# A change to a kernel

A Trainium2 kernel in raw Bass. Each change is traced through the code before it is run; then its result is given, and at the end why.

## The inputs

From the reference program:

~~~python
D_MODEL = 1024
BATCH = 1
SEQ = 512
DEPTH = 2
DEC_BATCH = 8
DEC_SEQ = 4
PAST_LEN = 4096
PAGE_SIZE = 128
N_MIXERS = 2
N_LRU = (DEPTH + 1) // 2
N_GDN = DEPTH // 2
CONV_W = 4
LRU_WIDTH = D_MODEL
LRU_BLOCKS = 4
LRU_BW = LRU_WIDTH // LRU_BLOCKS
LRU_C = 8.0
GDN_HEADS = 8
GDN_DK = 128
GDN_DV = 128
GDN_QK = GDN_HEADS * GDN_DK
GDN_VW = GDN_HEADS * GDN_DV
GDN_CONV_DIM = 2 * GDN_QK + GDN_VW
GDN_IN_DIM = GDN_CONV_DIM + GDN_VW + 2 * GDN_HEADS
GDN_CHUNK = 64
MEM_LEN = 256
XA_HEADS = 4
XA_HD = D_MODEL // XA_HEADS
D_FF = 3 * D_MODEL
N_EXPERTS = 8
TOP_K = 2
D_FF_EXPERT = D_FF // 2
DN_ALPHA = (2 * DEPTH) ** 0.25
DN_BETA = (8 * DEPTH) ** -0.25
LN_EPS = 1e-5
RMS_EPS = 1e-6
kernel_name = "hybrid_rglru_gdn_memxattn_decode_step"
~~~

The reference program's inputs, by name, type and shape:

~~~text
x_prompt: float32 [1, 512, 1024]
x_sample: float32 [8, 4, 1024]
mem_prompt: float32 [1, 256, 1024]
state_lru_h: float32 [1, 8, 1024]
state_lru_conv: float32 [1, 8, 3, 1024]
state_gdn_s: float32 [1, 8, 8, 128, 128]
state_gdn_conv: float32 [1, 8, 3, 3072]
cache_mem_k: float32 [2, 8, 256, 4, 256]
cache_mem_v: float32 [2, 8, 256, 4, 256]
ln_g: float32 [2, 3, 1024]
ln_b: float32 [2, 3, 1024]
xa_wq: float32 [2, 1024, 1024]
xa_wk: float32 [2, 1024, 1024]
xa_wv: float32 [2, 1024, 1024]
xa_wo: float32 [2, 1024, 1024]
lru_w_in: float32 [1, 1024, 2048]
lru_conv_w: float32 [1, 4, 1024]
lru_conv_b: float32 [1, 1024]
lru_gate_w: float32 [1, 4, 256, 512]
lru_gate_b: float32 [1, 4, 512]
lru_lambda: float32 [1, 1024]
lru_w_out: float32 [1, 1024, 1024]
gdn_w_in: float32 [1, 1024, 4112]
gdn_conv_w: float32 [1, 4, 3072]
gdn_a_log: float32 [1, 8]
gdn_dt_bias: float32 [1, 8]
gdn_norm_g: float32 [1, 128]
gdn_w_out: float32 [1, 1024, 1024]
ffn_w_gu: float32 [1, 1024, 6144]
ffn_w_down: float32 [1, 3072, 1024]
moe_router: float32 [1, 1024, 8]
moe_w_gu: float32 [1, 8, 1024, 3072]
moe_w_down: float32 [1, 8, 1536, 1024]
~~~

## The kernel

This version passes the check below. Parts that the changes do not touch are left out, as marked.

~~~python
import concourse.bass as bass
from concourse import mybir
from contextlib import ExitStack
P = 128
D, KT = 1024, 8
TP, NB, TS = 512, 8, 4
NS = NB * TS
T = TP + NS
HT = T // 2
CW, HIST = 4, 3
EXTP = HIST + TP
SEG = HIST + TS
EXT = EXTP + NB * SEG
# ... lines 14 to 16 left out
GH, C, NC = 8, 128, 4
NT = NC + 1
# ... lines 19 to 21 left out
LEVELS = 7
# ... lines 23 to 78 left out
    start, before = chain.base + chain.k, chain.total
# ... lines 80 to 93 left out
def trunk(nc, I, O):
    F, R = mybir.dt.float32, mybir.dt.float32r
    ALU, ACT, AX = mybir.AluOpType, mybir.ActivationFunctionType, mybir.AxisListType
    MUL, ADD, SUB = ALU.mult, ALU.add, ALU.subtract
    ds = bass.ds
    with ExitStack() as ctx:
# ... lines 100 to 105 left out
        flat = lambda v: v.rearrange("p a b -> p (a b)")
# ... lines 107 to 120 left out
        ps = ctx.enter_context(nc.psum_tensor("ps", [P, 8, 512], F))
# ... lines 122 to 146 left out
        ident, ones = tc("ident"), tc("ones")
# ... lines 148 to 154 left out
        dve_chain, act_chain = sem("dve_chain"), sem("act_chain")
# ... lines 156 to 199 left out
        d_row, d_hist, d_s0, d_ext, d_z, d_conv, d_silu, d_cso = (
            sem("d_row"), sem("d_hist"), sem("d_s0"), sem("d_ext"), sem("d_z"), sem("d_conv"), sem("d_silu"),
# ... lines 202 to 209 left out
        d_vn, d_vne, d_o, d_s, d_oe = sem("d_vn"), sem("d_vne"), sem("d_o"), sem("d_s"), sem("d_oe")
        d_svt, d_svte, d_svn, d_svne, d_so, d_sds, d_ssn, d_kdm = (
            sem("d_svt"), sem("d_svte"), sem("d_svn"), sem("d_svne"), sem("d_so"), sem("d_sds"), sem("d_ssn"),
# ... lines 213 to 247 left out
        tk = carve(room=WORK - KT * MEM)
# ... lines 249 to 252 left out
        L_h0 = tk(2, NB)
        L_sp = tk(6, KT)
        L_cst, L_hst = tk(KT, HIST + NB * HIST), tk(KT, 1 + NB)
        A_mem = work[:, WORK - KT * MEM:WORK].rearrange("p (a b) -> p a b", b=MEM)
        tk = carve()
# ... lines 258 to 263 left out
        A_p, A_pt = tk(4, MEM), tk(MT, TP)
        A_own = tk(KT, NB * NS)
        A_diag = A_own.rearrange("p g (b c) -> p g b c", b=NB)
        A_st = flat(A_pt).rearrange("p (a b) -> p a b", b=MEM)
# ... lines 268 to 270 left out
        own = bass.AP(A_own.tensor, A_own.offset, [A_own.ap[0], [NB * NS, KT], [NS + TS, NB], [1, TS]])
        crossed = ps[:, 3, 0:2 * P].rearrange("p (a h t) -> p h a t", a=2, h=XH)
        high, low = (v[:, :, TP:T].rearrange("p (h a) t -> p h a t", a=2) for v in (xh, xl))
        tk = carve()
# ... lines 275 to 289 left out
        tk = carve(moe_h, 2 * FT * T)
        T_x, M_in, M_y = tk(NT, D), [tk(2, D), tk(2, D)], tk(2, D)
        M_s, M_yt = tk(2, CMAX), tk(2, CMAX)
        tk = carve(moe_x, 2 * KT * T)
        Y_in = [(tk(D), tk(D)) for _ in range(NC)] + [(M_in[0][:, 0, :], M_in[0][:, 1, :])]
        tk = carve()
        G_eg, G_vb, G_dt, G_at = tk(2, T), [tk(NT, P) for _ in range(2)], [tk(NC, P) for _ in range(2)], [tk(NC, P) for _ in range(2)]
        G_u, G_bl, G_pt = [tk(NC, P) for _ in range(2)], tk(NC, P), tk(NC, P)
        G_ext, G_acc, G_ot = tk(3, EXT), tk(EXT), tk(T)
# ... lines 299 to 305 stand in the diff
        G_s = tk(2, P)
        G_s0, G_kdm = tk(NB, P), tk(NB, P)
        tk = carve(flat(x), KT * T)
        G_qkv = [tk(3, T) for _ in range(2)]
        G_z = [tk(T), tk(T), z2]
# ... lines 311 to 318 stand in the diff
        B_r = [tk(T) for _ in range(10)]
        nc_block = ctx.enter_context(nc.Block())
        @nc_block.sync
        def _(sp):
            def load(t, offset, shift, lo=0, hi=RAW):
                for j in range(lo, hi):
                    if offset is None:
                        ge(sp, w_used, t * RAW + (j + 1 - RAW))
                    else:
                        ge(sp, w_split, t * RAW + (j + 1 - RAW - offset))
# ... lines 329 to 375 left out
        def _(pool):
            nc.gpsimd.memset(flat(lnsq)[:, 0:D], 0.0).then_inc(zeroed, 1)
            pool.wait_ge(ld_tab, 16)
            one_col = tc("ones", 0, 1).to_broadcast((P, KT * P // PIECES))
            def split(t, first, offset):
                for j in range(RAW):
# ... lines 382 to 384 left out
                    for q in range(PIECES):
                        k0, k1 = q * KT // PIECES, (q + 1) * KT // PIECES
                        nc.gpsimd.tensor_tensor(flat(h1[:, k0:k1]), flat(r1[:, k0:k1]), one_col, MUL).then_inc(pool_hi, 1)
                    for q in range(PIECES):
                        k0, k1 = q * KT // PIECES, (q + 1) * KT // PIECES
                        pool.wait_ge(pool_hi, PIECES * t * RAW + (PIECES * (j - offset) + q + 1))
                        low = nc.gpsimd.tensor_tensor(flat(l1[:, k0:k1]), flat(r1[:, k0:k1]), flat(h1[:, k0:k1]).bitcast(F), SUB)
                    low.then_inc(w_split, 1)
            def turns(slot, n, first, offset):
                t0 = slot // RAW
                split(t0, first, offset)
                if n > RAW:
                    with pool.Fori(t0 + 1, t0 + n // RAW) as t:
                        split(t, 0, offset)
# ... lines 399 to 409 left out
            with pool.Else():
                pool.wait_ge(zero_st, 16 * ZEROS)
                pool.wait_ge(r_dve, SLOTTED)
                for tt in range(NT):
                    n = P if tt < NC else NS
                    pool.wait_ge(t_h, NT + tt + 1)
                    for m in range(2):
                        nc.gpsimd.indirect_dma_start(
                            out=rows_x, out_offset=bass.IndirectOffsetOnAxis(ap=R_slot[0:n, m, tt:tt + 1], axis=0),
# ... lines 419 to 438 left out
                for tt in range(NT):
                    n = P if tt < NC else NS
                    for m in range(2):
                        nc.gpsimd.indirect_dma_start(
                            out=Y_in[tt][m][0:n, :], out_offset=None, in_=rows_y,
                            in_offset=bass.IndirectOffsetOnAxis(ap=R_slot[0:n, m, tt:tt + 1], axis=0)).then_inc(c_in_y[tt], 16)
            pool.end_ifs()
        @nc_block.tensor
        def _(pe):
# ... lines 448 to 554 left out
            def attention(l):
# ... lines 556 to 586 left out
                for h in range(XH):
# ... lines 588 to 622 left out
                    if h == 1:
                        pe.wait_ge(ss_dve, 4 * l + S_PROB)
                        for mt in range(MT):
                            last = nc.tensor.transpose(ps[:, 3, mt * P:(mt + 1) * P], A_sp[:, mt * P:(mt + 1) * P], ident)
# ... lines 627 to 630 left out
            def experts(n, slot, direct, e0, first_ln):
                def one(e):
                    e36, e12, e8 = e * 36 + slot, (e + e0) * FT, (e + e0) * KT
                    def up(g):
                        opening = isinstance(g, int) and isinstance(e, int) and e == 0
                        if opening:
# ... lines 637 to 642 left out
                            for steps in pairs:
                                for _ in steps:
# ... lines 645 to 736 left out
            for _ in range(5):
# ... lines 738 to 745 left out
            for _ in first:
                pass
            pe.wait_ge(b_dve, ROWED)
            for tt in range(NT):
                n = P if tt < NC else NS
                for r in range(4):
                    last = nc.tensor.transpose(ps[0:n, 4, (tt * 4 + r) * GH:(tt * 4 + r + 1) * GH],
                                               B_r[r][0:GH, tt * P:tt * P + n], ident[0:GH, 0:GH])
# ... lines 754 to 764 left out
            def turn_kv(h):
# ... lines 766 to 768 left out
                for j in range(2):
                    for c in range(NC):
                        nc.tensor.transpose(ps[:, 2 + j, c * P:(c + 1) * P], G_qkv[h % 2][:, 1 + j, c * P:(c + 1) * P], ident)
                    last = nc.tensor.transpose(ps[0:NS, 7, j * P:(j + 1) * P], G_qkv[h % 2][:, 1 + j, TP:T], ident)
                    last.then_inc(d_tm, 1)
            def gram(h):
                pe.wait_ge(d_tma, 3 * h + 3)
                qkv = G_qkv[h % 2]
                for j in range(2):
                    for c in range(NC):
                        mm(ps[:, 2 + j, c * P:(c + 1) * P], qkv[:, 1, c * P:(c + 1) * P],
                           qkv[:, 1 - j, c * P:(c + 1) * P], start=True, stop=True)
                    last = mm(ps[0:NS, 7, 256 + j * NS:256 + (j + 1) * NS], qkv[:, 1, TP:T], qkv[:, 1 - j, TP:T], start=True, stop=True)
                    last.then_inc(d_kk, 1)
            def out_length(h):
                pe.wait_ge(d_osq, h + 1)
                if h + 1 < GH:
                    pe.wait_ge(d_ssn, h + 1)
                else:
                    pe.wait_ge(d_s, GH * NC)
# ... lines 789 to 810 stand in the diff
                    pe.wait_ge(d_at, h + 2)
                for b in range(NB):
                    last = mm(ps[:, 2 + b // 4, (b % 4) * P:(b % 4 + 1) * P], G_kdm[0:NS, b, :], G_svn[0:NS, :],
                              start=True, stop=True)
                last.then_inc(d_sds, 1)
            def head(h):
                following = project(h + 2) if h + 2 < GH else iter(())
                p = h % 2
                def fill(n):
                    for _ in range(n):
                        next(following, None)
                pe.wait_ge(d_bl, h + 1)
                ge(pe, d_oe, h)
                for c in range(NC):
                    nc.tensor.transpose(ps[:, 5, c * P:(c + 1) * P], G_bl[:, c, :], ident)
                nc.tensor.transpose(ps[0:NS, 7, 320:320 + NS], G_sbl[0:NS, :], ident[0:NS, 0:NS]).then_inc(d_pt, 1)
                fill(2)
                for v in range(1, LEVELS):
                    small = v < SLEVELS
                    pe.wait_ge(d_tt, h * (LEVELS - 1) + v)
                    if v == 1:
                        ge(pe, d_s, h * NC)
                    for c in range(NC):
                        last = mm(ps[:, 4, c * P:(c + 1) * P], G_dt[p][:, c, :], G_t[:, c, :], start=True, stop=True)
                    if small:
                        last = mm(ps[0:NS, 7, 352:352 + NS], G_sdt[0:NS, p, :], G_st[0:NS, :], start=True, stop=True)
# ... lines 837 to 846 left out
                    pe.wait_ge(d_pte, h * (LEVELS - 1) + v)
                    pe.wait_ge(d_ute, h * LEVELS + v)
                    if v < LEVELS - 1:
# ... lines 850 to 855 left out
                    if small:
                        last = mm(ps[0:NS, 7, 384:384 + NS], G_spt[0:NS, :], G_su[0:NS, p, :], start=True, stop=True)
# ... lines 858 to 861 left out
                pe.wait_ge(d_ute, h * LEVELS + LEVELS)
                for c in range(NC):
                    mm(ps[:, 4, c * P:(c + 1) * P], G_kb[p][:, c, :], G_u[p][:, c, :], start=True, stop=True)
                last = mm(ps[:, 5, 0:NS], G_kb[p][0:NS, NC, :], G_su[0:NS, p, :], start=True, stop=True)
                last.then_inc(d_wt, 1)
                fill(1)
                pe.wait_ge(d_wte, h + 1)
                pe.wait_ge(d_qg, h + 1)
                for c in range(NC):
                    if c:
                        pe.wait_ge(d_s, h * NC + c)
                    last = mm(ps[:, 6, c * P:(c + 1) * P], G_u[p][:, c, :], G_vb[p][:, c, :], start=True, stop=(c == 0))
                    if c:
# ... lines 875 to 883 stand in the diff
                        sample_state(h)
                    fill(1)
                    pe.wait_ge(d_vne, h * NC + (c + 1))
                    last = mm(ps[:, 4, c * P:(c + 1) * P], G_kd[p][:, c, :], G_vn[:, c % 2, :], start=True, stop=True)
                    last.then_inc(d_o, 1)
                    if c == 0 and h + 1 < GH:
                        pe.wait_ge(d_at, h + 2)
                    last = mm(ps[:, 7, c * P:(c + 1) * P], G_vn[:, c % 2, :], G_at[p][:, c, :], start=True, stop=(c == 0))
                    if c:
                        last = mm(ps[:, 7, c * P:(c + 1) * P], G_s[:, (c + 1) % 2, :], G_qg[:, c * P:(c + 1) * P], start=False, stop=True)
                last.then_inc(d_so, 1)
                fill(100)
            for v in range(1, LEVELS):
                last = nc.tensor.transpose(ps[:, 5 + v // 4, (v % 4) * P:(v % 4 + 1) * P], tc("levels", v * P, (v + 1) * P), ident)
            last.then_inc(b_pe, 1)
            following = project(1)
            def fill(n):
                for _ in range(n):
# ... lines 902 to 919 left out
            def turn_tokens(lo, hi):
                for i in range(lo, hi):
# ... lines 922 to 925 left out
                    for k in range(4):
                        last = nc.tensor.transpose(ps[0:w, TBANK[i], k * P:(k + 1) * P], x[:, 4 * hf + k, tt * P:tt * P + w], ident)
# ... lines 928 to 946 left out
            def expert_rows(r):
# ... lines 948 to 951 left out
                for k in range(KT):
                    o = (k % 2) * CMAX
                    last = nc.tensor.transpose(ps[:, 4 + k // 2, o:o + P], M_in[r % 2][:, 0, k * P:(k + 1) * P], ident)
                    if c > P:
                        last = nc.tensor.transpose(ps[:, 4 + k // 2, o + c - P:o + c], M_in[r % 2][:, 1, k * P:(k + 1) * P], ident)
                last.then_inc(m_x, 1)
            def turn(r, d):
# ... lines 959 to 962 left out
                elif d == 0 and r + 1 < NE:
                    pe.wait_ge(m_xe, KT // 2 * (r + 2))
                last = nc.tensor.transpose(ps[:, 4 + d % 2, 0:P], M_yt[:, d % 2, 0:P], ident)
                if c > P:
                    last = nc.tensor.transpose(ps[:, 4 + d % 2, P:2 * P], M_yt[:, d % 2, c - P:c], ident)
# ... lines 968 to 1000 left out
            with pe.If(over > 0):
                pe.wait_ge(r_dve, GATES)
                for tt in range(NC):
                    nc.tensor.transpose(ps[0:NE, 5, tt * P:(tt + 1) * P], R_gp[:, tt, :], ident)
                nc.tensor.transpose(ps[0:NE, 6, 0:NS], R_gp[0:NS, NC, :], ident[0:NS, 0:NS]).then_inc(r_pe, 1)
# ... lines 1006 to 1009 left out
            with pe.Else():
# ... lines 1011 to 1014 left out
                for tt in range(NT):
                    n = P if tt < NC else NS
                    pe.wait_ge(c_norm, tt + 1)
                    for hf in range(2):
# ... lines 1019 to 1021 left out
                        for k in range(4):
                            last = nc.tensor.transpose(ps[:, b, k * P:k * P + n], T_x[0:n, tt, (4 * hf + k) * P:(4 * hf + k + 1) * P],
                                                       ident[0:n, 0:n])
# ... lines 1025 to 1027 left out
        def _(act):
# ... lines 1029 to 1037 left out
            def kv(l, t):
                act.wait_ge(w_used, kv_at(l, t) + 1)
                if l == 1 and t < 4:
                    s(A(A_st[:, t, :], ps[:, 2 * (t % 2), 0:MEM], ACT.Copy), kv_ev, 16 * l + t + 1)
                elif t < 8:
                    s(A(A_k[:, t, :], ps[:, 2 * (t % 2), 0:MEM], ACT.Copy), kv_ev, 16 * l + t + 1)
                else:
                    s(A(A_v[:, :, (t - 8) * P:(t - 7) * P], ps[:, 2 * (t % 2), 0:MEM].rearrange("p (a b) -> p a b", b=P),
                        ACT.Copy), kv_ev, 16 * l + t + 1)
# ... lines 1047 to 1050 left out
            for k in range(KT):
                s(A(xh[:, k, :], x[:, k, :], ACT.Copy), x_split_h, k + 1)
# ... lines 1053 to 1057 left out
            for i in range(ZEROS):
                n = min(P, ROWS - i * P)
                act.dma_start(rows_x[i * P:i * P + n, :], flat(lnsq)[0:n, 0:D]).then_inc(zero_st, 16)
# ... lines 1061 to 1072 left out
            def upper(n, k):
                act.wait_ge(ln_n, n * KT + k + 1)
                s(A(xh[:, k, :], x[:, k, :], ACT.Identity, bias=pc("lnb", n * 8 + k, n * 8 + k + 1),
                    scale=pc("lng", n * 8 + k, n * 8 + k + 1)), ln_xh, n * KT + k + 1)
            def result(n, k):
                act.wait_ge(ln_n, n * KT + k + 1)
                s(A(x[:, k, :], x[:, k, :], ACT.Identity, bias=pc("lnb", n * 8 + k, n * 8 + k + 1),
                    scale=pc("lng", n * 8 + k, n * 8 + k + 1)), ln_x, n * KT + k + 1)
# ... lines 1081 to 1247 left out
            s(A(B_r[5][0:GH, :], B_r[5][0:GH, :], ACT.Exp, scale=-1.0))
            s(A(B_r[9][0:GH, 0:1], pc("alog")[0:GH, :], ACT.Exp), b_act, RATE)
            def ext(h, j):
                act.wait_ge(w_used, S_GDN + 4 * h + j + 1)
                ge(act, d_conv, 3 * (h - 1) + j + 1)
                s(A(G_ext[:, j, HIST:HIST + HT], ps[:, 0, 0:HT], ACT.Copy))
                s(A(G_ext[:, j, HIST + HT:HIST + TP], ps[:, 1, 0:TP - HT], ACT.Copy))
                s(A(G_ext[:, j, EXTP:EXT].rearrange("p (a b) -> p a b", b=SEG)[:, :, HIST:SEG],
                    ps[:, 1, TP - HT:HT].rearrange("p (a b) -> p a b", b=TS), ACT.Copy), d_ext, 3 * h + j + 1)
            def conv_state(h):
                ge(act, d_cso, 16 * h)
                s(A(G_cst[:, :, 0:HIST], G_ext[:, :, TP:EXTP], ACT.Copy))
                for j in range(3):
                    s(A(G_cst[:, j, HIST:].rearrange("p (a b) -> p a b", b=HIST),
                        G_ext[:, j, EXTP:EXT].rearrange("p (a b) -> p a b", b=SEG)[:, :, TS:SEG], ACT.Copy))
# ... lines 1263 to 1274 left out
            def silu(h, j):
                act.wait_ge(d_conv, 3 * h + j + 1)
                s(A(G_qkv[h % 2][:, j, :], G_qkv[h % 2][:, j, :], ACT.Silu), d_silu, 3 * h + j + 1)
                if j < 2:
                    ge(act, d_qk, 2 * (h - 1) + j + 1)
                    s(A(G_rs[:, j, :], G_qkv[h % 2][:, j, :], ACT.Square), d_sq, 2 * h + j + 1)
# ... lines 1281 to 1283 left out
            def unit(h):
                for j in range(2):
                    s(A(G_rs[:, j, :], G_rs[:, j, :], ACT.Exp, scale=-0.5), d_std, 2 * h + j + 1)
            def decay(h):
                act.wait_ge(d_arg, h + 1)
                s(A(G_dt[h % 2], G_dt[h % 2], ACT.Exp))
                s(A(G_sdt[0:NS, h % 2, :], G_sdt[0:NS, h % 2, :], ACT.Exp), d_dt, h + 1)
            def grow(h):
                act.wait_ge(d_row, 32 * (h + 1))
                ge(act, d_ssn, h - 1)
                s(A(G_eg[:, h % 2, :], G_gc, ACT.Exp), d_egr, h + 1)
            def state_in(h):
                ge(act, d_sout, 32 * h)
                act.dma_start(G_s0, I["gdn_s0"][h].rearrange("p (a b) -> p a b", a=NB)).then_inc(d_s0, 16)
            def out_square(h):
                act.wait_ge(d_oe, h + 1)
                s(A(G_sq, G_ot, ACT.Square), d_osq, h + 1)
            def out_log(h):
                act.wait_ge(d_oss, h + 1)
                s(A(two(G_ors[:, :]), pair(1 if h + 1 < GH else 2), ACT.Ln, bias=pc("eps6"), scale=1.0 / P), d_olog, h + 1)
            def out_scale(h):
                s(A(G_ors[:, :], G_ors[:, :], ACT.Exp, scale=-0.5), d_ostd, h + 1)
            def state_out(h):
                act.wait_ge(d_ssn, h + 1)
                act.dma_start(O["gdn_ss"][h].rearrange("p (a b) -> p a b", a=NB), G_s0).then_inc(d_sout, 16)
            def out_high(h):
                act.wait_ge(d_on, h + 1)
                s(A(hh[:, h, :], G_ot, ACT.Copy), d_yh, h + 1)
# ... lines 1312 to 1342 left out
            def head(h):
# ... lines 1344 to 1365 left out
                    grow(h + 1)
                act.preload_act_table_set("silu_and_others")
                if pro:
                    ext(h + 2, 1)
                if h:
                    state_out(h - 1)
                    out_high(h - 1)
                    state_in(h)
                if pro:
# ... lines 1375 to 1391 stand in the diff
                    gate_z(h + 2)
                act.wait_ge(d_s, h * NC + NC)
                act.dma_start(O["gdn_sp"][h], G_s[:, (NC - 1) % 2, :]).then_inc(d_sout, 16)
            for h in range(GH):
                head(h)
            act.preload_act_table_set("natural_log")
            out_square(GH - 1)
            out_log(GH - 1)
            out_scale(GH - 1)
# ... lines 1401 to 1418 left out
            for i in range(2 * NT):
# ... lines 1420 to 1422 left out
                s(A(T_x[0:w, tt, 512 * hf:512 * hf + 512], ps[0:w, TBANK[i], :], ACT.Copy), t_h, i + 1)
            act.wait_ge(r_dve, DIFFERENCE)
            s(A(R_w[:, :, 0:1], R_w[:, :, 0:1], ACT.Exp), r_act, EXPONENT)
            def expert_rows(r):
                c = CAPS[r]
                act.wait_ge(m_x, r + 1)
                for i in range(KT // 2):
                    s(A(M_x[:, r % 2, 2 * i:2 * i + 2, 0:c],
                        ps[:, 4 + i, 0:2 * CMAX].rearrange("p (a b) -> p a b", b=CMAX)[:, :, 0:c], ACT.Copy),
                      m_xe, KT // 2 * r + i + 1)
            def evict(r, d):
# ... lines 1434 to 1436 left out
                elif r:
                    act.wait_ge(m_tr, (r - 1) * KT + KT - 1 + d)
                s(A(M_yt[:, d % 2, 0:CAPS[r]], ps[:, 2 + d % 2, 0:CAPS[r]], ACT.Copy), m_yt, r * KT + d + 1)
# ... lines 1440 to 1451 left out
            def columns(tt):
                n = P if tt < NC else NS
                for hf in range(2):
                    act.wait_ge(c_tr, 2 * tt + hf + 1)
                    for i in range(4):
                        k = 4 * hf + i
                        s(A(x[:, k, tt * P:tt * P + n], ps[:, 2 * (tt % 2) + hf, i * P:i * P + n], ACT.Identity,
                            bias=pc("lnb", 40 + k, 41 + k), scale=pc("lng", 40 + k, 41 + k)),
                          *((c_ev, 2 * tt + hf + 1) if i == 3 else ()))
                act.dma_start(O["y"][:, :, tt * P:tt * P + n], x[:, :, tt * P:tt * P + n]).then_inc(out_done, 16)
            with act.If(over > 0):
                for k in range(KT):
                    s(A(xh[:, k, :], x[:, k, :], ACT.Copy), ln_xh, KT * (NLN - 2) + k + 1)
# ... lines 1465 to 1471 left out
                def one(e):
                    gate_row(e, isinstance(e, int))
                    e36, e12 = e * 36 + S_MOE, (e + HALVES) * FT
                    def up(g):
                        for j in range(2):
# ... lines 1477 to 1480 left out
                            s(A(hh[:, ds(g * 2 + j, 1), :], F_h[:, j:j + 1, :], ACT.Copy), f_hh, e12 + g * 2 + (j + 1))
# ... lines 1482 to 1484 left out
            with act.Else():
# ... lines 1486 to 1490 left out
                for tt in range(NT):
# ... lines 1492 to 1494 left out
                    s(A(C_rs[0:n, tt, :], C_rs[0:n, tt, :], ACT.Exp, scale=-0.5), c_rstd, tt + 1)
# ... lines 1496 to 1500 left out
        def _(dve):
# ... lines 1502 to 1510 left out
            def layer_norm(n):
                def centre(k):
                    s(V.scalar_tensor_tensor(two(x[:, k, :]), pair(3), -1.0 / D, two(x[:, k, :]), MUL, ADD))
# ... lines 1514 to 1528 left out
            def last_norm(n):
# ... lines 1530 to 1532 left out
                for k in range(KT):
                    s(V.scalar_tensor_tensor(two(x[:, k, :]), pair(2), -1.0 / D, two(x[:, k, :]), MUL, ADD), ln_d, k + 1)
# ... lines 1535 to 1537 left out
            def add_tile(t, n):
                if t:
                    s(V.tensor_tensor(lnsq[:, 0, :], x[:, 0, :] if t == 1 else lnsq[:, 0, :], x[:, t, :], ADD),
                      *((z_sum, n + 1) if t == KT - 1 else ()))
            def add_square(t, n):
                if t:
                    dve.wait_ge(z_pw, KT * n + t + 1)
                    add = V.tensor_tensor(lnsq[:, 1, :], lnsq[:, 1, :], lnr[:, :], ADD)
                    s(add, *((z_acc, (KT - 2) * n + t) if t < KT - 1 else (z_sq, n + 1)))
            def residual(slot, n):
                done = (0, 1, 1, 2, 3)[n]
                for t in range(8):
                    if n == 3:
                        s(V.tensor_tensor(x[:, t, :], xh[:, t, :].bitcast(F), xl[:, t, :].bitcast(F), ADD))
                    dve.wait_ge(w_used, slot + t + 1)
                    s(V.scalar_tensor_tensor(two(x[:, t, :]), two(x[:, t, :]), ALPHA, pair(t % 2), MUL, ADD),
# ... lines 1554 to 1556 left out
            def attention(l):
                s(V.memset(A_own, 0.0))
                dve.wait_ge(q_ev, 8 * (l + 1))
                s(V.tensor_copy(own, A_q[:, :, TP:T].rearrange("p g (b c) -> p g b c", c=TS)), ss_dve, 4 * l + S_QUERY)
# ... lines 1561 to 1585 left out
            def experts(n, slot, e0, gated, n_ln):
                def one(e):
# ... lines 1588 to 1602 left out
                    for d in range(KT):
                        dve.wait_ge(w_used, e36 + (24 + ((d + 1) * FT + KT - 1) // KT))
                        s(V.scalar_tensor_tensor(two(x[:, d, :]), two(x[:, d, :]), ALPHA if first else 1.0, pair(d % 4), MUL, ADD),
# ... lines 1606 to 1614 left out
            def log1p_half(e, t0, t1, t2):
                s(V.tensor_scalar(t0, e, 2.0, None, ADD))
# ... lines 1617 to 1620 left out
                for m in range(7, 0, -1):
                    s(V.scalar_tensor_tensor(t2, t2, 1.0 / (2 * m + 1), t1, ADD, MUL))
                s(V.scalar_tensor_tensor(t2, t2, 1.0, t0, ADD, MUL))
# ... lines 1624 to 1629 left out
            s(V.tensor_tensor(sp0[0], sp0[0], sp0[4], ADD))
# ... lines 1631 to 1634 left out
            h0v = pc("h0").rearrange("p (a b) -> p a b", b=NB)
            lhv = pc("lhist").rearrange("p (a b) -> p a b", b=NB * HIST)
            def conv(ext, acc, out, w, bias, taps=range(CW), done=()):
                if 0 in taps and bias is None:
                    s(V.tensor_scalar(acc, ext[:, 0:CONV], w(0), None, MUL))
                elif 0 in taps:
                    s(V.tensor_scalar(acc, ext[:, 0:CONV], w(0), bias, MUL, ADD))
                for j in (1, 2):
                    if j in taps:
                        s(V.scalar_tensor_tensor(acc, ext[:, j:j + CONV], w(j), acc, MUL, ADD))
                if 3 in taps:
                    s(V.scalar_tensor_tensor(out[:, 0:TP], ext[:, 3:3 + TP], w(3), acc[:, 0:TP], MUL, ADD))
                    seg = ext[:, EXTP:EXT].rearrange("p (a b) -> p a b", b=SEG)[:, :, HIST:SEG]
                    a7 = acc[:, EXTP:EXTP + (NB - 1) * SEG].rearrange("p (a b) -> p a b", b=SEG)[:, :, 0:TS]
                    o7 = out[:, TP:TP + (NB - 1) * TS].rearrange("p (a b) -> p a b", b=TS)
                    s(V.scalar_tensor_tensor(o7, seg[:, 0:NB - 1, :], w(3), a7, MUL, ADD))
                    s(V.scalar_tensor_tensor(out[:, T - TS:T], ext[:, EXT - TS:EXT], w(3), acc[:, CONV - TS:CONV], MUL, ADD),
                      *done)
            def lru_convolve(b):
# ... lines 1654 to 1656 left out
                for j in range(2):
# ... lines 1658 to 1662 left out
                    s(V.tensor_copy(L_cst[:, k, 0:HIST], L_ext[:, j, TP:EXTP]))
                    s(V.tensor_copy(L_cst[:, k, HIST:].rearrange("p (a b) -> p a b", b=HIST),
                                    L_ext[:, j, EXTP:EXT].rearrange("p (a b) -> p a b", b=SEG)[:, :, TS:SEG]),
                      lru_cst, 2 * b + j + 1)
            def lru(b):
# ... lines 1668 to 1674 left out
                for j in range(2):
                    dve.wait_ge(lru_act, 4 * b + j + 1)
                    s(V.tensor_tensor(L_b[:, j, :], L_a[:, j, :], L_a[:, j, :], MUL))
                    s(V.scalar_tensor_tensor(L_t[:, j, :], L_b[:, j, :], 1.0, L_t[:, j, :], ADD, MUL), lru_dve, 6 * b + j + 3)
                for j in range(2):
                    k = 2 * b + j
                    a, t, bt, h0 = L_a[:, j, :], L_t[:, j, :], L_b[:, j, :], L_h0[:, j, :].unsqueeze(2)
                    a0 = a[:, TP:T].rearrange("p (a b) -> p a b", b=TS)[:, :, 0:1]
                    b0 = bt[:, TP:T].rearrange("p (a b) -> p a b", b=TS)[:, :, 0:1]
# ... lines 1684 to 1687 left out
                    s(V.tensor_tensor(b0, b0, h0, ADD))
                    s(V.tensor_tensor_scan(t, a, bt, 0.0, MUL, ADD))
                    s(V.tensor_copy(L_hst[:, k, 0:1], t[:, TP - 1:TP]))
                    s(V.tensor_copy(L_hst[:, k, 1:], t[:, TP:T].rearrange("p (a b) -> p a b", b=TS)[:, :, TS - 1]))
# ... lines 1692 to 1711 left out
            idb = ident.unsqueeze(1).to_broadcast((P, NC, P))
# ... lines 1713 to 1718 left out
            def convolve(h, j, lo=0, hi=CW):
                if lo == 0:
                    dve.wait_ge(d_ext, 3 * h + j + 1)
                conv(G_ext[:, j, :], G_acc[:, 0:CONV], G_qkv[h % 2][:, j, :], lambda t: gcw[:, h, j, t:t + 1], None,
                     taps=range(lo, hi), done=(d_conv, 3 * h + j + 1))
            def argument(h):
                dve.wait_ge(d_row, 32 * (h + 1))
                for c in range(NC):
                    s(V.scalar_tensor_tensor(G_dt[h % 2][:, c, :], G_gc[:, c * P:(c + 1) * P], G_cols[:, c, 0, h:h + 1], mincl, SUB, ALU.min))
                s(V.scalar_tensor_tensor(G_sdt[0:NS, h % 2, :], G_gc[0:NS, TP:T], G_cols[0:NS, NC, 0, h:h + 1], tc("smincl")[0:NS, :], SUB, ALU.min),
                  d_arg, h + 1)
            def unit(h, j):
                dve.wait_ge(d_std, 2 * h + j + 1)
                s(V.scalar_tensor_tensor(G_qkv[h % 2][:, j, :], G_qkv[h % 2][:, j, :], P ** -0.5 if j == 0 else 1.0, G_rs[:, j, :], MUL, MUL),
                  d_qk, 2 * h + j + 1)
            def damped(h):
                dve.wait_ge(d_dt, h + 1)
                s(V.tensor_tensor(G_bl, G_dt[h % 2], G_be[:, 0:TP].rearrange("p (a b) -> p a b", b=P), MUL))
                s(V.tensor_tensor(G_sbl[0:NS, :], G_sdt[0:NS, h % 2, :], G_be[0:NS, TP:T], MUL))
            def scaled(h):
                dve.wait_ge(d_tm, 2 * h + 2)
                for i, (j, dst, r) in enumerate(((0, G_kb, 2), (0, G_kd, 3), (1, G_vb, 1))):
# ... lines 1741 to 1743 left out
            def weights(h):
                dve.wait_ge(d_kk, 2 * h + 2)
                s(V.tensor_tensor(G_at[h % 2], b4(3), G_dt[h % 2], MUL))
                s(V.tensor_tensor(G_sat[0:NS, h % 2, :], ps[0:NS, 7, 256 + NS:256 + 2 * NS], G_sdt[0:NS, h % 2, :], MUL))
                s(V.tensor_tensor(G_dt[h % 2], b4(2), G_bl, MUL))
                s(V.tensor_tensor(G_sdt[0:NS, h % 2, :], ps[0:NS, 7, 256:256 + NS], G_sbl[0:NS, :], MUL), d_at, h + 1)
            def first_level(h):
                s(V.tensor_tensor(G_sbl[0:NS, :], G_sdt[0:NS, h % 2, :], tc("levels", 0, NS)[0:NS, :], MUL))
                s(V.tensor_tensor(G_bl, G_dt[h % 2], tc("levels", 0, P).unsqueeze(1).to_broadcast((P, NC, P)), MUL), d_bl, h + 1)
                s(V.tensor_tensor(G_su[0:NS, h % 2, :], ident[0:NS, 0:NS], G_sbl[0:NS, :], SUB))
                s(V.tensor_tensor(G_u[h % 2], idb, G_bl, SUB), d_ute, h * LEVELS + 1)
# ... lines 1755 to 1761 stand in the diff
                dve.wait_ge(d_sds, h + 1)
                s(V.tensor_tensor(G_s0[:, 0:4, :], G_s0[:, 0:4, :], b4(2), ADD))
                s(V.tensor_tensor(G_s0[:, 4:8, :], G_s0[:, 4:8, :], b4(3), ADD), d_ssn, h + 1)
            def out_norm(h):
                dve.wait_ge(d_ostd, h + 1)
                s(V.tensor_tensor(G_ot, G_ot, G_ors[:, :], MUL))
                s(V.scalar_tensor_tensor(G_ot, G_ot, pc("ng"), G_z[h % 3], MUL, MUL), d_on, h + 1)
            def out_low(h):
                dve.wait_ge(d_yh, h + 1)
                split_low(hl[:, h, :], G_ot, hh[:, h, :], d_yl, h + 1)
# ... lines 1772 to 1777 stand in the diff
            dve.wait_ge(b_act, RATE)
            log1p_half(g8(5), g8(6), g8(7), g8(8))
            s(V.scalar_tensor_tensor(g8(4), g8(4), 0.0, g8(8), ALU.max, ADD))
            s(V.tensor_scalar(g8(4), g8(4), B_r[9][0:GH, 0:1], -1.0, MUL, MUL))
            s(V.memset(g8(6), 1.0))
            s(V.memset(B_r[6][0:GH, 0:TP].rearrange("p (a b) -> p a b", b=C)[:, :, 0:1], 0.0))
            s(V.memset(B_r[6][0:GH, TP:T].rearrange("p (a b) -> p a b", b=TS)[:, :, 0:1], 0.0))
            s(V.tensor_tensor_scan(g8(0), g8(6), g8(4), 0.0, MUL, ADD))
            for lo, hi, w in ((0, TP, C), (TP, T, TS)):
# ... lines 1787 to 1799 left out
            s(V.tensor_copy(G_masks[:, 0:3, :], ps[:, 5, P:4 * P].rearrange("p (a b) -> p a b", b=P)))
            s(V.tensor_copy(G_masks[:, 3:LEVELS - 1, :], ps[:, 6, 0:3 * P].rearrange("p (a b) -> p a b", b=P)), b_dve, COLUMNS + 1)
# ... lines 1802 to 1815 left out
            def head(h):
# ... lines 1817 to 1819 left out
                dve.wait_ge(d_pt, h * LEVELS + 1)
                s(V.tensor_tensor(G_st[0:NS, :], ident[0:NS, 0:NS], ps[0:NS, 7, 320:320 + NS], SUB))
                s(V.tensor_tensor(G_t, idb, b4(5), SUB), d_tt, h * (LEVELS - 1) + 1)
                if h:
                    out_state(h - 1)
                for v in range(1, LEVELS):
                    small = v < SLEVELS
                    dve.wait_ge(d_pt, h * LEVELS + v + 1)
                    if small:
                        s(V.tensor_tensor(G_spt[0:NS, :], ps[0:NS, 7, 352:352 + NS], G_masks[0:NS, v - 1, 0:NS], MUL))
                    s(V.tensor_tensor(G_pt, b4(4), G_masks[:, v - 1, :].unsqueeze(1).to_broadcast((P, NC, P)), MUL),
                      d_pte, h * (LEVELS - 1) + v)
                    if v == 2 and pro:
                        history(h + 2)
# ... lines 1834 to 1839 stand in the diff
                    s(V.tensor_tensor(G_u[p], G_u[p], b4(6), SUB), d_ute, h * LEVELS + (v + 1))
                    if v == 1:
                        dve.wait_ge(d_egr, h + 1)
                        s(V.tensor_tensor(G_qg, G_eg[:, p, :], G_qkv[p][:, 0, :], MUL), d_qg, h + 1)
                        if nxt:
                            argument(h + 1)
                    if v == 3:
                        if nxt:
                            unit(h + 1, 0)
# ... lines 1849 to 1864 left out
                s(V.tensor_tensor(G_kdm[0:NS, :, :], G_kd[p][0:NS, NC:NT, :].to_broadcast((NS, NB, P)),
                                  tc("smask")[0:NS, :].unsqueeze(2).to_broadcast((NS, NB, P)), MUL), d_kdm, h + 1)
# ... lines 1867 to 1869 left out
                for c in range(NC):
                    dve.wait_ge(d_o, h * NC + (c + 1))
                    if c:
                        s(V.scalar_tensor_tensor(G_s[:, c % 2, :], G_s[:, (c + 1) % 2, :], G_eg[:, p, c * P + P - 1:c * P + P],
                                                 ps[:, 4, c * P:(c + 1) * P], MUL, ADD), d_s, h * NC + (c + 1))
# ... lines 1875 to 1910 left out
            s(V.tensor_tensor(R_sel[:, 0:NC, :], R_g[:, 0:NC, :], R_o[:, 0:NC, :], ADD))
            s(V.tensor_tensor(R_sel[0:NS, NC, :], R_g[0:NS, NC, :], R_o[0:NS, NC, :], ADD))
            s(V.tensor_copy(R_cum[:, 1, :], R_sel[:, 0, :]))
            for u in range(1, NT):
                s(V.tensor_tensor(R_cum[:, u + 1, :], R_cum[:, u, :], R_sel[:, u, :], ADD), *((r_dve, CHOSEN) if u == NT - 1 else ()))
# ... lines 1916 to 1920 left out
            s(V.tensor_reduce(R_over, R_ov, AX.X, ALU.max), r_dve, COUNTED)
# ... lines 1922 to 1925 left out
            s(V.tensor_reduce(R_start, R_pb, AX.X, ADD))
            s(V.tensor_tensor(R_sl[:, 0:NC, :], ps[:, 4, 0:NC * 8].rearrange("p (a b) -> p a b", b=8),
                              R_start.unsqueeze(1).to_broadcast((P, NC, 8)), ADD))
            s(V.tensor_tensor(R_sl[0:NS, NC, :], ps[0:NS, 4, NC * 8:NT * 8], R_start[0:NS, :], ADD))
            for m, src in ((0, R_g), (1, R_o)):
                s(V.tensor_tensor(R_tmp, R_sl, src, MUL))
                s(V.tensor_reduce(R_at[:, m, :], R_tmp, AX.X, ADD))
            s(V.tensor_copy(R_slot, R_at), r_dve, SLOTTED)
            dve.wait_ge(r_act, EXPONENT)
            s(V.tensor_scalar(R_w[:, :, 1:2], R_w[:, :, 0:1], 1.0, None, ADD))
# ... lines 1936 to 1954 left out
            with dve.If(over > 0):
# ... lines 1956 to 1960 left out
                s(V.tensor_tensor(R_g, R_g, R_o, ADD))
# ... lines 1962 to 1965 left out
                s(V.tensor_reduce(R_gp, R_mix.rearrange("p t (r e) -> p t r e", e=NE), AX.X, ADD), r_dve, GATES)
                dve.wait_ge(r_pe, TURNED)
                s(V.tensor_copy(R_row[0:NE, 0:TP], ps[0:NE, 5, :]), r_row, 1)
                s(V.tensor_copy(R_row[0:NE, TP:T], ps[0:NE, 6, 0:NS]), r_row, 2)
                experts(NE, S_MOE, HALVES, True, 5)
                last_norm(5)
            with dve.Else():
# ... lines 1973 to 1981 left out
                def statistics(tt):
# ... lines 1983 to 1985 left out
                    for m in range(2):
                        s(V.scalar_tensor_tensor(z, Y_in[tt][m][0:n, :], R_w[0:n, tt, 1 - m:2 - m], z, MUL, ADD))
# ... lines 1988 to 2083 left out
    I = {k: nc.dram_tensor(k, v.shape, f32, kind="ExternalInput").ap() for k, v in ins.items()}
# ... lines 2085 to 2100 left out
~~~

## The check

Each version is built for the chip and then run in the instruction-level simulator with its race detector on. The run must end, and the outputs must be finite and agree with the reference within bounds. A version can fail by a data race, a semaphore race, a deadlock, NaN or inf, wrong values, a read of memory that it has not written, or a refusal by the build. The simulator fills memory that was never written with NaN and refuses most reads of bytes that still belong to an earlier tile.

## Change 1, to the kernel above

~~~diff
--- before.py
+++ after.py
@@ -299,7 +299,7 @@
         G_gc, G_be = tk(T), tk(T)
         G_rs = tk(2, T)
         G_sdt, G_sat, G_su = tk(2, NS), tk(2, NS), tk(2, NS)
-        G_sbl, G_st, G_spt, G_swt = tk(NS), tk(NS), tk(NS), tk(NS)
+        G_sbl, G_st, G_spt, G_fold = tk(NS), tk(NS), tk(NS), tk(NS)
         G_hist, G_cst = tk(3, NB * HIST), tk(3, HIST + NB * HIST)
         G_cols = tk(NT, 4, GH)
         z2 = tk(T)
@@ -311,8 +311,12 @@
         tk = carve(moe_h[:, S0:S0 + 4 * T], 4 * T)
         G_kd, G_t, G_vn, G_svn = [tk(NT, P) for _ in range(2)], tk(NC, P), tk(2, P), tk(P)
         tk = carve(moe_h[:, S1:S1 + 4 * T], 4 * T)
-        G_kb, G_masks, G_svt = [tk(NT, P) for _ in range(2)], tk(LEVELS - 1, P), tk(NS)
+        G_kb, G_masks = [tk(NT, P) for _ in range(2)], tk(LEVELS - 1, P)
         G_wt = G_pt
+        G_spread = flat(G_t)
+        spread = [G_spread[:, i * NB * NS:(i + 1) * NB * NS].rearrange("p (b c) -> p b c", b=NB) for i in range(2)]
+        own_s = [bass.AP(v.tensor, v.offset, [v.ap[0], [NS + TS, NB], [1, TS]]) for v in spread]
+        G_strips = [v[:, 0:2, :] for v in G_dt]
         G_sq, G_qg = lnsq[:, 0, :], lnsq[:, 1, :]
         G_ors = lnr
         tk = carve()
@@ -789,22 +793,22 @@
                 for hf in range(2):
                     last = mm(ps[:, (2 if h + 1 < GH else 4) + hf, 0:HT], ones, G_sq[:, hf * HT:(hf + 1) * HT], start=True, stop=True)
                 last.then_inc(d_oss, 1)
+            def sample_strips(h):
+                pe.wait_ge(d_s0, 16 * (h + 1))
+                for i in range(2):
+                    for b in range(NB):
+                        j = b % 4
+                        last = mm(ps[NS * j:NS * j + NS, 5, i * P:(i + 1) * P], spread[i][:, b, :], G_s0[:, b, :],
+                                  start=(b < 4), stop=(b >= 4))
+                last.then_inc(d_svt, 1)
             def sample_v(h):
-                pe.wait_ge(d_s0, 16 * (h + 1))
-                for b in range(NB):
-                    mm(ps[:, 5, 64 + b * TS:64 + (b + 1) * TS], G_s0[:, b, :], G_swt[:, b * TS:(b + 1) * TS],
-                       start=(b == 0), stop=False)
-                last = mm(ps[:, 5, 64:64 + NS], G_vb[h % 2][0:NS, NC, :], G_su[0:NS, h % 2, :], start=False, stop=True)
-                last.then_inc(d_svt, 1)
-            def sample_turn(h):
                 pe.wait_ge(d_svte, h + 1)
-                nc.tensor.transpose(ps[0:NS, 5, 128:256], G_svt, ident).then_inc(d_svn, 1)
+                mm(ps[0:NS, 5, 256:384], G_fold, G_strips[h % 2][:, 0, :], start=True, stop=False)
+                mm(ps[0:NS, 5, 256:384], G_su[0:NS, h % 2, :], G_vb[h % 2][0:NS, NC, :], start=False, stop=True).then_inc(d_svn, 1)
             def sample_out(h):
                 pe.wait_ge(d_svne, h + 1)
-                for b in range(NB):
-                    mm(ps[:, 5, 256 + b * TS:256 + (b + 1) * TS], G_s0[:, b, :],
-                       G_qg[:, TP + b * TS:TP + (b + 1) * TS], start=(b == 0), stop=False)
-                mm(ps[:, 5, 256:256 + NS], G_svn[0:NS, :], G_sat[0:NS, h % 2, :], start=False, stop=True)
+                mm(ps[:, 5, 384:384 + NS], G_strips[h % 2][:, 1, :], G_fold, start=True, stop=False)
+                mm(ps[:, 5, 384:384 + NS], G_svn[0:NS, :], G_sat[0:NS, h % 2, :], start=False, stop=True)
             def sample_state(h):
                 pe.wait_ge(d_kdm, h + 1)
                 if h + 1 < GH:
@@ -875,9 +879,9 @@
                         last = mm(ps[:, 6, c * P:(c + 1) * P], G_wt[:, c, :], G_s[:, (c + 1) % 2, :], start=False, stop=True)
                     last.then_inc(d_vn, 1)
                     if c == 0:
+                        sample_strips(h)
+                    elif c == 1:
                         sample_v(h)
-                    elif c == 1:
-                        sample_turn(h)
                     elif c == 2:
                         sample_out(h)
                     else:
@@ -1375,17 +1379,17 @@
                     ext(h + 2, 2)
                     silu(h + 2, 0)
                 act.wait_ge(d_wt, h + 1)
-                s(A(G_swt, ps[:, 5, 0:NS], ACT.Copy, scale=-1.0))
+                s(A(own_s[0], ps[:, 5, 0:NS].rearrange("p (a b) -> p a b", b=TS), ACT.Copy, scale=-1.0))
                 s(A(G_wt, ps[:, 4, :].rearrange("p (a b) -> p a b", b=P), ACT.Copy, scale=-1.0), d_wte, h + 1)
                 for c in range(NC):
                     act.wait_ge(d_vn, h * NC + (c + 1))
                     s(A(G_vn[:, c % 2, :], ps[:, 6, c * P:(c + 1) * P], ACT.Copy), d_vne, h * NC + (c + 1))
                     if c == 0:
                         act.wait_ge(d_svt, h + 1)
-                        s(A(G_svt, ps[:, 5, 64:64 + NS], ACT.Copy), d_svte, h + 1)
+                        s(A(G_strips[h % 2], ps[:, 5, 0:2 * P].rearrange("p (a b) -> p a b", b=P), ACT.Copy), d_svte, h + 1)
                     if c == 1:
                         act.wait_ge(d_svn, h + 1)
-                        s(A(G_svn[0:NS, :], ps[0:NS, 5, 128:256], ACT.Copy), d_svne, h + 1)
+                        s(A(G_svn[0:NS, :], ps[0:NS, 5, 256:384], ACT.Copy), d_svne, h + 1)
                 if pro:
                     rows(h + 2)
                     silu(h + 2, 1)
@@ -1755,7 +1759,7 @@
             def out_parts(h):
                 dve.wait_ge(d_so, h + 1)
                 s(V.tensor_copy(G_ot[:, 0:TP], ps[:, 7, :]))
-                s(V.tensor_copy(G_ot[:, TP:T], ps[:, 5, 256:256 + NS]), d_oe, h + 1)
+                s(V.tensor_copy(G_ot[:, TP:T], ps[:, 5, 384:384 + NS]), d_oe, h + 1)
             def out_state(h):
                 egl = G_eg[:, h % 2, TP:T].rearrange("p (a b) -> p a b", b=TS)[:, :, TS - 1:TS].to_broadcast((P, NB, P))
                 s(V.tensor_tensor(G_s0, G_s0, egl, MUL))
@@ -1772,6 +1776,7 @@
             g8 = lambda i: B_r[i][0:GH, :]
             dve.wait_ge(b_pe, 1)
             s(V.memset(G_ext[:, :, 0:HIST], 0.0))
+            s(V.tensor_reduce(G_fold, ident.rearrange("p (a b) -> p b a", b=NS), AX.X, ADD))
             dve.wait_ge(b_act, BETA)
             s(V.tensor_scalar(two(g8(4)), pair(2)[32:32 + GH], pc("dtb")[0:GH, :], None, ADD))
             s(V.scalar_tensor_tensor(g8(5), g8(4), -1.0, g8(4), MUL, ALU.max), b_dve, ARGUMENT)
@@ -1834,6 +1839,9 @@
                     if v < LEVELS - 1:
                         dve.wait_ge(d_ut, h * (LEVELS - 2) + v)
                         s(V.tensor_tensor(G_t, G_t, b4(5), SUB), d_tt, h * (LEVELS - 1) + (v + 1))
+                    if v == LEVELS - 1:
+                        s(V.memset(G_spread, 0.0))
+                        s(V.tensor_copy(own_s[1], G_qg[:, TP:T].rearrange("p (a b) -> p a b", b=TS)))
                     dve.wait_ge(d_uu, h * (LEVELS - 1) + v)
                     if small:
                         s(V.tensor_tensor(G_su[0:NS, p, :], G_su[0:NS, p, :], ps[0:NS, 7, 384:384 + NS], SUB))
~~~

### Trace

1. Hunks in order.
- Names: `G_swt` [P,32] becomes `G_fold`.
- Carves: `G_svt` leaves the S1 carve. `G_spread = flat(G_t)`, two `spread` views [P,8,32], `own_s` APs, and `G_strips` over blocks 0:2 of each `G_dt` are added.
- PE: `sample_strips` is new and writes bank 5 columns 0:256. `sample_v` writes 256:384 on partitions 0:32. `sample_out` writes 384:416. `sample_turn` goes.
- PE schedule: strips at c=0, v at c=1, out at c=2.
- ACT: evicts into `own_s[0]`, `G_strips` and `G_svn`, with `d_wte`, `d_svte` and `d_svne`.
- DVE: `out_parts` reads 384:416, a `tensor_reduce` makes `G_fold`, and a memset plus a copy run at v=6.

2. Space and shapes. `G_t` is `tk(NC, P)`, 512 floats. Two views of NB*NS = 256 floats fill it exactly. `own_s` has steps 36 and 1, so its last element is 7*36+3 = 255, inside its view. Block b starts at 36b = 32b+4b, which is row b of `spread` at columns 4b..4b+3. S1 now needs 1280+768 = 2048 floats of 2176. S0 needs 1280+512+256+128 = 2176, unchanged. The ACT input is `ps[:, 5, 0:NS]` as [P,8,4] and matches the output.

3. Is the fold algebra right? `ident` viewed as "p (a b) -> p b a" with b=32 is [P,32,4]. The sum over a gives 1 where p % 32 == n. In `sample_strips`, b goes to quadrant j = b % 4, and its output row 32j+4b+t holds the product of token (b,t) with `G_s0[:, b, :]`. Rows of other tokens get zero. Quadrant 0 gets b=0 (rows 0..3) and b=4 (rows 16..19). Quadrant 3 gets b=3 (12..15) and b=7 (28..31). `G_fold` as stationary sums the four quadrants to [32,128]. `G_su` as stationary with `G_vb` moving is the transpose of the old product, so it too is token by value. The old turn through `G_svt` is therefore not needed. The sign stays in the `scale=-1.0` of `own_s[0]`. In `sample_out`, strips[:,1,:] stationary and fold moving give [128,32], the old layout. The values agree.

4. Accumulation bits. i=0: b=0..3 start in quadrants 0..3. The Trainium skill's PSUM page says a first matmul clears the bank's bits on the written quadrants only, so b=1 does not touch quadrant 0. b=4..7 find their bits set and add. i=1: b=0 clears quadrant 0 bits over the whole bank, but columns 0:128 there are already complete and data stays. b=4 adds at 128:256. `sample_v` starts in quadrant 0 and finishes on the next instruction; `sample_out` does so over all quadrants. No group in bank 5 stays open across another's start.

5. Are outputs at partitions 0/32/64/96 legal? M is 32 and K is 128. TensorE's column tile follows the output's start partition, and these four are the allowed starts. All eight products use the full row span, so the row-tile collision does not arise. Matmul N is 128 or 32, within a bank. The builder's `mm` helper is not printed, but its operands are of the same carved kind as before, and `pair(2)[32:32 + GH]` is read elsewhere as a PSUM result at partition 32.

6. Does the memset of `G_spread` hit a live `G_t`? At v=6 DVE has passed `dve.wait_ge(d_pt, h * LEVELS + v + 1)`, for h=0 the value 7. The increment belongs to the v=6 product that reads `G_t` into bank 4; lines 837 to 846 are left out, but DVE uses this same wait before reading `b4(4)`. The `d_ut` product exists only for v<6, and v=5's was awaited. A v=6 small product, if there is one, would read `G_spt` and `G_su`; the large one's lines are partly hidden, and `G_u`'s update from bank 6 is its counterpart, with no need of T. The one doubt is closed as far as the text allows.

7. Are the new contents of `spread` ready? DVE runs memset, then the copy from `G_qg[:, TP:T]`; `G_qg` was formed at v=1. Both precede `d_ute` = 7h+7 on DVE's chained stream. PE waits for that value before `d_wt`, and ACT waits `d_wt` before writing `own_s[0]`. So memset comes before ACT's write. ACT then writes `G_wt` with `d_wte`, which PE awaits before the strips. The two `own_s` halves are disjoint. At head 7 the same numbers are 56 and 8.

8. Reuse in the next head. `G_t` is rewritten after `d_pt` of head h+1, posted by PE transposes after head h's strips; matmuls complete in program order. The strips overwrite `G_dt[h%2]` only after `d_svt`, behind the v=6 product. `argument(h+1)` and decay touch the other parity. `argument(h+2)` runs at v=1 of head h+1, past a `d_pt` wait that follows `sample_out(h)`. No overlap.

9. Bank 5 between engines. ACT's read of 0:32 ends before `d_wte`. Its read of 0:256 ends before `d_svte`, awaited by `sample_v`. Its read of 256:384 ends before `d_svne`, awaited by `sample_out`. In between PE writes banks 4, 6, 7 and the projection's banks. DVE reads 384:416 after `d_so`, and head h+1's bank 5 transposes are behind `ge(pe, d_oe, h)` with the new h. DVE's `b4(5)` read of v=5 is finished before v=6. Every byte read was written: strips on all 128 partitions, v on 0:32, out on all.

10. Counts and hang. Each head increments `d_svt`, `d_svte`, `d_svn` and `d_svne` once. PE c=0 posts `d_vn` then `d_svt`; ACT c=0 takes both and posts `d_svte`. PE c=1 needs `d_s` = 4h+1 and posts `d_vn` before `sample_v`; ACT takes `d_vn` then `d_svn`. No cycle. `G_s0` is read for both products under `d_s0` 16(h+1), and DVE updates it only in the next head.

11. Is `G_fold` safe from setup to head 7? It is written after `b_pe`. `B_r` starts again at `carve()` with 10*544 = 5440 floats. The G tiles before `G_bl` sum to 1088+1280+1024+1024+1024 = 5440, so B_r ends there, and `G_fold` lies near 11,750. Earlier tenants there, layer 0's attention tiles among them, are partly in left-out lines. PE's earlier reads precede `b_pe`; an unfinished output DMA or ACT read at that offset cannot be excluded from print. No printed line overwrites it during the heads. PE's first read comes after many chained DVE signals. The reduce is fp32, SBUF only, in the argument form of `R_start`.

12. Weighing. Algebra, bits, banks and semaphore counts all close. The riskiest new access is the memset of `G_spread` over `G_t`, closed by the `d_pt` wait at v=6, with `d_ute` ordering it before the readers. The residual risk is the early `G_fold` write over a hidden older tenant. The forecast is a pass.

Verdict before the run: it passes the check (chance of passing: 84 in 100).

### Result

The version passed the check. It also gave the right result on a Trainium2 chip.

## Why change 1 passed

A near version failed with a data race:

~~~text
RaceCondition: Single-core race (core 0)
WRITE(x) without proper synchronization with prior op READ(x) which is DVE instruction #568, but this WRITE is only synchronized with DVE instructions through #565.
Prior Instruction I-22637 : DVE TensorTensor wait:S[dve_chain]>=293 out=[dt.float32@moe_h_50_set+5888:[[13056, 128], [36, 8], [1, 4]]] in=[dt.float32@work_set+512:[[15200, 128], [1, 32]], dt.float32@x_set+512:[[4352, 128], [1, 32]]] op=AluOpType.mult  update:S[dve_chain]++1
Current Instruction I-19083 : ACT Activation wait:S[d_conv]>=7 out=[dt.float32@x_set:[[4352, 128], [1, 544]]] in=[dt.float32@x_set:[[4352, 128], [1, 544]], 0, 1, 0] func=ActivationFunctionType.Silu  update:S[d_silu]++1
~~~

From that version to this one:

~~~diff
--- before.py
+++ after.py
@@ -1842,6 +1842,5 @@
                     if v == LEVELS - 1:
                         s(V.memset(G_spread, 0.0))
-                        s(V.tensor_tensor(own_s[1], G_eg[:, p, TP:T].rearrange("p (a b) -> p a b", b=TS),
-                                          G_qkv[p][:, 0, TP:T].rearrange("p (a b) -> p a b", b=TS), MUL))
+                        s(V.tensor_copy(own_s[1], G_qg[:, TP:T].rearrange("p (a b) -> p a b", b=TS)))
                     dve.wait_ge(d_uu, h * (LEVELS - 1) + v)
                     if small:
~~~

The fragile place is the v = 6 fill of `own_s[1]`. It needs head h's scaled query, and by then that query's buffer is being recycled for head h + 2. The line that keeps it right is `s(V.tensor_copy(own_s[1], G_qg[:, TP:T]...` . `G_qg` sits in `lnsq` and is formed at v = 1 by `s(V.tensor_tensor(G_qg, G_eg[:, p, :], G_qkv[p][:, 0, :], MUL), d_qg, h + 1)`. Its next printed write is at v = 1 of the next head.

The near version multiplied again at v = 6 from `G_eg` and `G_qkv[p][:, 0, TP:T]`. The message names that read, `x_set+512`, as DVE #568, with output steps 36 and 1. The ACT write is `silu(2, 0)`: it waits `S[d_conv]>=7`, which is 3·2+0+1, and rewrites all 544 columns at `x_set`. That wait orders it only after DVE #565.

The convolution that posts the 7, `convolve(2, 0)`, writes the same `G_qkv[0][:, 0, :]`. It therefore stands before #568 on DVE, so the late read would likely also have met head 2's data instead of head 0's. Its call is in left-out lines, and the wrong values were not run to a comparison.

The rule comes from the message and the code: a wait on a counter covers DVE's work only up to the increment that meets it.

The trace in hindsight. The forecast was right. Step 7 decided it, with "`G_qg` was formed at v=1"; it never asked what the v = 6 read would have met in `G_qkv`.

- Step 4: "No group in bank 5 stays open across another's start" is false. Quadrant 0's group, b = 0 to b = 4, is open while b = 1, 2 and 3 start, in other quadrants.
- Step 5: "All eight products" is false. `sample_strips` issues 16.

Step 6 rested on left-out lines, and its v = 6 small product was a guess, since `SLEVELS` is not printed. Step 9's projection banks and, in part, step 11's older tenants were also left out. The pass shows no race at `G_fold` or `G_spread` in the simulator; the chip run shows a right result.

To carry over. When an operand is read later in a software-pipelined loop, check whether its double buffer has already been handed to head h + 2, by comparing the new read's place with the increment that releases the next writer.
